# A change to a kernel

A Trainium2 kernel in raw Bass. Each change is traced through the code before it is run; then its result is given, and at the end why.

## The inputs

From the reference program:

~~~python
D_MODEL = 1024
BATCH = 1
SEQ = 256
DEPTH = 1
CHUNK = 64
EPS = 1e-6
ATTN_HEAD_DIM = 64
ATTN_WIDTH = D_MODEL // 2
ATTN_HEADS = ATTN_WIDTH // ATTN_HEAD_DIM
LEFT_CHUNKS = 8
BAND = (LEFT_CHUNKS + 1) * CHUNK
REL_CLIP = 128
N_REL = 2 * REL_CLIP + 1
DN_HEAD_DIM = 128
DN_WIDTH = D_MODEL - ATTN_WIDTH
DN_HEADS = DN_WIDTH // DN_HEAD_DIM
CONV_WIDTH = 4
MIX_WIDTH = ATTN_WIDTH + DN_WIDTH
IN_PROJ_WIDTH = 3 * ATTN_WIDTH + 4 * DN_WIDTH + 2 * DN_HEADS
PEER_HEADS = 8
PEER_KEY_DIM = 256
PEER_HALF = PEER_KEY_DIM // 2
N_KEYS = 128
N_EXPERTS = N_KEYS * N_KEYS
PEER_TOPK = 16
PEER_BLOCK = 128
HG_HEADS = 8
HG_DK = 128
HG_DV = 128
HG_KEY_WIDTH = HG_HEADS * HG_DK
HG_WIDTH = HG_HEADS * HG_DV
SB_HEADS = 16
SB_DH = 64
SB_WIDTH = SB_HEADS * SB_DH
SB_BLOCK = 128
FF_HIDDEN = (8 * D_MODEL + 3 * 256 - 1) // (3 * 256) * 256
IN_SPLITS = (HG_KEY_WIDTH, HG_KEY_WIDTH, HG_WIDTH, HG_WIDTH, SB_WIDTH, SB_WIDTH, SB_WIDTH, D_MODEL, D_MODEL)
IN_WIDTH = sum(IN_SPLITS)
def setup_inputs(seed=0):
    out = dict(first_inputs(seed))
    for name, value in second_inputs(seed + 1).items():
        if name != "x":
            out[name + "_2"] = value
    return out
def setup_inputs(seed=0):
    import zlib
    import numpy as np
    out = dict(_drawn_inputs(seed))
    spreads = {}
    factors = {'norm1_gain': 5.356,
     'attn_q_gain': 8.0,
     'attn_k_gain': 8.0,
     'attn_out_gain': 23.629,
     'dn_a_log': 3.118,
     'dn_out_gain': 7.685,
     'norm2_gain': 10.959,
     'peer_query_gain': 13.057,
     'norm1_gain_2': 3.928,
     'hg_out_norm_2': 107.8,
     'sb_q_norm_2': 40.235,
     'sb_k_norm_2': 36.854,
     'norm2_gain_2': 14.806}
    for name, (base, spread) in spreads.items():
        noise = np.random.default_rng([zlib.crc32(name.encode()), seed]).standard_normal(out[name].shape)
        drawn = base * np.exp(spread * noise) if base else spread * noise
        out[name] = jnp.asarray(drawn.astype(out[name].dtype))
    for name, factor in factors.items():
        out[name] = (out[name] * factor).astype(out[name].dtype)
    return out
~~~

## The kernel

This version passes the check below. Parts that the changes do not touch are left out, as marked.

~~~python
from contextlib import ExitStack
import concourse.bass as bass
from concourse import mybir
F32 = mybir.dt.float32
F32R = mybir.dt.float32r
U32 = mybir.dt.uint32
ALU = mybir.AluOpType
ACT = mybir.ActivationFunctionType
AX = mybir.AxisListType.X
P = 128
D = 1024
KT = D // P
S = 256
TT = S // P
EPS = 1e-6
NEG = -1e30
SLOTS = 4
# ... lines 18 to 22 left out
O_CONST = 0
O_GATE2 = 1536
O_X_HI = O_GATE2 + D
O_X_LO = O_X_HI + KT * S
# ... lines 27 to 34 left out
class Stream:
    def __init__(self, ring, landed, lo_ready, turned):
        self.ring, self.landed, self.lo_ready, self.turned = ring, landed, lo_ready, turned
        self.segments, self.count, self.issued, self.units, self.mods = [], 0, 0, 0, 0
    def add(self, count, source, cols, turned=False):
# ... lines 40 to 53 left out
    def load(self, sp, n, rounds, j, seg):
        start, _, source, cols, _, _, _ = seg
        if n >= SLOTS:
            for s0, count, _, _, used, per, unit0 in self.segments:
                if s0 <= n - SLOTS < s0 + count:
                    sp.wait_ge(used, rounds * (per * SLOTS) + (unit0 + per * (n - SLOTS - s0 + 1)))
        dst = self.ring[:, (n % SLOTS) * SLOT:(n % SLOTS + 1) * SLOT].rearrange("p (k n) -> p k n", n=cols)
        sp.dma_start(dst, source(rounds, j)).then_inc(self.landed[n % SLOTS], 16)
    def issue(self, sp, upto):
        for seg in self.segments:
            start, count = seg[0], seg[1]
            lo, hi = max(self.issued, start), min(upto, start + count)
# ... lines 66 to 80 left out
class Steps:
    def __init__(self, eng, sem, done=0):
        self.eng, self.sem, self.done = eng, sem, done
# ... lines 84 to 87 left out
class Pieces:
    def __init__(self, pieces):
        self.pieces = pieces
# ... lines 91 to 93 left out
        _, k, tokens = key
        return self.piece(k)[:, k if k < 2 else (k + 2) % 4, tokens]
def build(nc, A, out):
    with ExitStack() as ctx:
# ... lines 98 to 100 left out
        ps = ctx.enter_context(nc.psum_tensor("ps", [P, 8, 512], F32))
        psf = ps[:, :, :].rearrange("p b n -> p (b n)")
# ... lines 103 to 106 left out
        rel_ext = nc.dram_tensor("rel_ext", (8, 384), F32, kind="Internal").ap()
        stage_sems = []
        def lasting_sem(name):
            return ctx.enter_context(nc.semaphore(name))
        def sem(name):
            stage_sems.append(nc.alloc_semaphore(name))
            return stage_sems[-1]
# ... lines 114 to 117 left out
        def at(off, *shape):
            n = 1
            for s in shape:
                n *= s
            v = lead[:, off:off + n] if off < O_R else mem[:, off - O_R:off - O_R + n]
            if len(shape) == 2:
                v = v.rearrange("p (a b) -> p a b", b=shape[1])
            elif len(shape) == 3:
                v = v.rearrange("p (a b c) -> p a b c", b=shape[1], c=shape[2])
            return v
        def wide(ap, n):
            return ap.unsqueeze(2).to_broadcast([ap.shape[0], ap.shape[1], n])
        ident = at(O_CONST, P)
        ones = at(O_CONST + 128, P)
# ... lines 132 to 139 left out
        tiny = at(O_CONST + 1160, 160)
        gain_cols = at(O_CONST + 1320, 4, KT)
        norm_scale, norm_shift = at(O_CONST + 1352, KT), at(O_CONST + 1360, KT)
# ... lines 143 to 155 left out
        x_hi, x_lo = atr(O_X_HI, KT, S), atr(O_X_LO, KT, S)
        w_hi, w_lo = ([atr(o, BUFFERS, UNIT)[:, i, :] for i in range(BUFFERS)] for o in (O_W_HI, O_W_LO))
        landed = [lasting_sem(f"landed{i}") for i in range(SLOTS)]
        hi_ready, lo_ready = lasting_sem("hi_ready"), lasting_sem("lo_ready")
        unit_used, mod_used = lasting_sem("unit_used"), lasting_sem("mod_tile_used")
# ... lines 161 to 198 left out
        n_wo = st.add(4, row_chunks(A["w_o_2"][0]), D)
        n_ffi = st.add(22, column_chunks(A["w_ffn_in_2"][0], 0), 512)
        n_ffo = st.add(11, row_chunks(A["w_ffn_out_2"][0]), D)
        def split_hi(act, n, g, u, rounds):
            if u == 0:
                act.wait_ge(landed[n % SLOTS], rounds * 16 + st.landed_value(n))
            act.wait_ge(unit_used, rounds * (UPC * SLOTS) + (g + 1))
            act.copy(w_hi[g % BUFFERS], st.words(n, u * UNIT, UNIT)).then_inc(hi_ready, 1)
        def split_lo(dve, n, g, u, rounds):
            dve.wait_ge(hi_ready, rounds * (UPC * SLOTS) + (g + 1))
            dve.tensor_tensor(w_lo[g % BUFFERS], st.words(n, u * UNIT, UNIT), w_hi[g % BUFFERS].bitcast(F32),
                              ALU.subtract).then_inc(lo_ready, 1)
        def await_unit(pe, g, rounds):
            pe.wait_ge(lo_ready, rounds * (UPC * SLOTS) + (g + 1))
# ... lines 213 to 217 left out
        def product_group(pe, c, g, rounds, kind, left, norm=None):
# ... lines 219 to 234 left out
        def split_groups(eng, split, at_unit, seg, groups, evacuate, beside=None, done=0, last=True):
# ... lines 236 to 248 left out
        def hi_groups(act, seg, groups, evacuate, done=0):
            split_groups(act, split_hi, 4, seg, groups, evacuate, done=done)
        def lo_groups(dve, seg, groups, evacuate, done=0):
            split_groups(dve, split_lo, 3, seg, groups, evacuate, done=done)
        def norm_his(act, norm, seg, early=1):
# ... lines 254 to 260 left out
        def norm_los(dve, norm, seg, early=1):
# ... lines 262 to 270 left out
        def transposes(pe, pairs):
            for o, i in pairs:
                last = pe.transpose(o, i, ident[0:i.shape[0], 0:i.shape[0]])
            return last
        def turn_rows(pe, rows, s_t, b0=0):
            for q in range(4):
                transposes(pe, [(psf[:, b0 * 512 + (k * TT + tt) * P:b0 * 512 + (k * TT + tt + 1) * P],
                                 rows[:, tt, k * P:(k + 1) * P])
                                for k in (2 * q, 2 * q + 1) for tt in range(TT)]).then_inc(s_t, 1)
        def turned_hi(act, s_t, s_hi, b0=0, o_hi=O_X_HI):
            for q in range(4):
                act.wait_ge(s_t, b0 + q + 1)
                act.copy(atr(o_hi, KT * S)[:, q * 512:(q + 1) * 512], ps[:, b0 + q, :]).then_inc(s_hi, 1)
        def turned_lo(dve, s_hi, s_lo, b0=0, o_hi=O_X_HI, o_lo=O_X_LO):
            for q in range(4):
                dve.wait_ge(s_hi, b0 + q + 1)
                hi, lo = (atr(o, KT * S)[:, q * 512:(q + 1) * 512] for o in (o_hi, o_lo))
                dve.tensor_tensor(lo, ps[:, b0 + q, :], hi.bitcast(F32), ALU.subtract).then_inc(s_lo, 1)
        x = at(O_R, TT, D)
        O_MODS = O_R + TT * D
        O_S = O_MODS + 6 * D
# ... lines 292 to 295 left out
        O_P1 = O_S + 3 * D
# ... lines 297 to 306 left out
        O_B = O_A + TT * D
# ... lines 308 to 319 left out
        s_fill = [lasting_sem(f"fill_loaded{i}") for i in range(FILLS)]
        gate_turned = at(O_R + 4 * D, P)[0:KT]
        s_mod = lasting_sem("mod_tile_done")
# ... lines 323 to 358 left out
        def norm_roots(act, rows, src, s_sq, s_src=None):
            for tt in range(TT):
                if s_src is not None:
                    act.wait_ge(s_src, tt + 1)
                act.activation(rows[:, tt, :], src[:, tt, :], ACT.Square, accum_out=tiny[:, tt:tt + 1]).then_inc(s_sq, 1)
            act.wait_ge(s_sq, TT)
            return act.activation(tiny[:, 2:4], tiny[:, 0:2], ACT.Sqrt, bias=eps, scale=1.0 / D)
        def load_roots(act):
            act.activation(tiny[:, 6:7], eps, ACT.Sqrt)
        class Norm:
            def __init__(self, tag, rows, src, scale, shift=None, full=None, bank0=4):
                self.bank0 = bank0
                self.rows, self.src, self.scale, self.shift, self.full = rows, src, scale, shift, full
                (self.s_inv, self.s_h, self.s_t, self.s_full, self.s_hi, self.s_lo) = (sem(f"{tag}_{n}") for n in (
                    "inverse", "rows", "transposed", "full", "hi", "lo"))
            def inverse(self, dve):
                dve.reciprocal(tiny[:, 4:6], tiny[:, 2:4]).then_inc(self.s_inv, 1)
                dve.wait_ge(self.s_inv, 1)
                dve.tensor_scalar(self.rows[:, 0, :], self.src[:, 0, :], tiny[:, 4:5], None, ALU.mult).then_inc(self.s_h, 1)
            def other_row(self, act):
                act.wait_ge(self.s_inv, 1)
                act.activation(self.rows[:, 1, :], self.src[:, 1, :], ACT.Identity, scale=tiny[:, 5:6]).then_inc(self.s_h, 1)
            def turn(self, pe):
                pe.wait_ge(self.s_h, TT)
                turn_rows(pe, self.rows, self.s_t, self.bank0)
            def bank(self, k):
                return ps[:, self.bank0 + k // 2, k % 2 * S:(k % 2 + 1) * S]
            def hi(self, act, q):
                act.wait_ge(self.s_t, q + 1)
                for k in (2 * q, 2 * q + 1):
                    act.activation(x_hi[:, k, :], self.bank(k), ACT.Identity, scale=self.scale[:, k:k + 1],
                                   bias=0.0 if self.shift is None else self.shift[:, k:k + 1]).then_inc(self.s_hi, 1)
            def lo(self, dve, q):
                dve.wait_ge(self.s_hi, 2 * q + 2)
                ks = (2 * q, 2 * q + 1)
                if self.shift is None:
                    for k in ks:
                        dve.scalar_tensor_tensor(out=x_lo[:, k, :], in0=self.bank(k), scalar=self.scale[:, k:k + 1],
                                                 in1=x_hi[:, k, :].bitcast(F32), op0=ALU.mult,
                                                 op1=ALU.subtract).then_inc(self.s_lo, 1)
                    return
                for k in ks:
                    dve.tensor_scalar(self.full[:, k, :], self.bank(k), self.scale[:, k:k + 1], self.shift[:, k:k + 1],
                                      ALU.mult, ALU.add).then_inc(self.s_full, 1)
                for k in ks:
                    dve.wait_ge(self.s_full, k + 1)
                    dve.tensor_tensor(x_lo[:, k, :], self.full[:, k, :], x_hi[:, k, :].bitcast(F32), ALU.subtract)\
# ... lines 406 to 411 stand in the diff
                self.turned, self.first = turned, first
                self.s_out, self.s_col = sem(f"{tag}_turned_out"), sem(f"{tag}_columns")
            def turn_out(self, act):
                for q in range(4):
                    act.wait_ge(self.s_t, q + 1)
                    act.copy(self.turned[:, 2 * q:2 * q + 2, :].rearrange("p k t -> p (k t)"), ps[:, self.bank0 + q, :])\
                        .then_inc(self.s_out, 1)
            def columns(self, act, k):
                act.wait_ge(mod_used, 2 * k + 2)
                act.activation(self.shift[:, k:k + 1], mod_cols[:, k:k + 1], ACT.Identity, bias=mod_bias[:, k:k + 1])
                act.activation(self.scale[:, k:k + 1], mod_cols[:, KT + k:KT + k + 1], ACT.Identity,
                               scale=gain_cols[:, 0, k:k + 1], bias=self.first[:, k:k + 1]).then_inc(self.s_col, 1)
            def parts(self, act, k):
                act.wait_ge(self.s_out, k // 2 + 1)
                act.wait_ge(self.s_col, k + 1)
                for o, s in ((x_hi, self.s_hi), (self.full, self.s_full)):
                    act.activation(o[:, k, :], self.turned[:, k, :], ACT.Identity, scale=self.scale[:, k:k + 1],
                                   bias=self.shift[:, k:k + 1]).then_inc(s, 1)
            def low_part(self, dve, k):
                dve.wait_ge(self.s_hi, k + 1)
                dve.wait_ge(self.s_full, k + 1)
                dve.tensor_tensor(x_lo[:, k, :], self.full[:, k, :], x_hi[:, k, :].bitcast(F32), ALU.subtract)\
                    .then_inc(self.s_lo, 1)
        class Turn:
            def __init__(self, tag, rows):
                self.rows = rows
                self.s_t, self.s_hi, self.s_lo = (sem(f"{tag}_{n}") for n in ("transposed", "hi", "lo"))
            def inverse(self, dve):
                pass
            def other_row(self, act):
                pass
            def turn(self, pe):
                turn_rows(pe, self.rows, self.s_t, 4)
            def pair(self, v, q):
                return v[:, 2 * q:2 * q + 2, :].rearrange("p k t -> p (k t)")
            def hi(self, act, q):
                act.wait_ge(self.s_t, q + 1)
                act.copy(self.pair(x_hi, q), ps[:, 4 + q, :]).then_inc(self.s_hi, 1)
            def lo(self, dve, q):
                dve.wait_ge(self.s_hi, q + 1)
                dve.tensor_tensor(self.pair(x_lo, q), ps[:, 4 + q, :], self.pair(x_hi, q).bitcast(F32), ALU.subtract)\
                    .then_inc(self.s_lo, 1)
            def await_k(self, pe, k):
                pe.wait_ge(self.s_lo, k // 2 + 1)
        AHEAD = 4
        s_c, s_x, s_csil, s_ba_in, s_cols = (sem(n) for n in ("c_loaded", "x_loaded", "c_silu", "w_ba_loaded", "cols_loaded"))
        s_const, s_gain, s_pool = lasting_sem("constants"), lasting_sem("gains_loaded"), sem("pool_steps")
        s_xsq, s_xstd, s_first = sem("x_squares"), sem("x_std"), sem("scale_base")
        HA, DA = 8, 64
# ... lines 461 to 471 left out
        (s_par, s_ext, s_ext_out, s_bias, s_sq, s_sum, s_std, s_inv) = (sem("att_" + n) for n in (
# ... lines 473 to 481 left out
        WIDE = SLOT // UNIT
# ... lines 483 to 485 left out
        with nc.Block() as block:
# ... lines 487 to 503 left out
            def _(pool):
# ... lines 505 to 520 left out
                for blk in range(2):
                    src = bass.AP(rel_ext.tensor, 1 + P * blk, [[1, P], [384, HA], [1, P]])
                    pool.dma_start(bias_r[:, :, blk * P:(blk + 1) * P], src).then_inc(s_bias, 16)
# ... lines 524 to 578 left out
            def out_of(b, c):
                bank = ps[:, 2 * (c % WIDE) + b, :]
# ... lines 581 to 586 left out
            def _(dve):
                def mods(k):
                    dve.wait_ge(landed[n_ada[k] % SLOTS], st.landed_value(n_ada[k]))
# ... lines 590 to 623 left out
                def inverse_std(first):
                    dve.wait_ge(s_std, 1 + first // HA)
                    step(dve.reciprocal(by_head(64, first), by_head(32, first)))
                    if first == 0:
                        step(dve.tensor_scalar(by_head(64, 0), by_head(64, 0), DA ** -0.5, None, ALU.mult))
                        dve.sem_inc(s_inv, 1)
# ... lines 630 to 665 left out
            def _(act):
                act.dma_start(taps_rows, A["dn_conv_w"][0].rearrange("i (t c) -> (i t) c", c=P)).then_inc(s_taps, 16)
                act.dma_start(mod_bias, A["b_ada"]).then_inc(s_cols, 16)
                for i, name in enumerate(("norm1_gain", "norm2_gain", "norm1_gain_2", "norm2_gain_2")):
                    act.dma_start(gain_cols[:, i, :], A[name]).then_inc(s_cols if i == 0 else s_gain, 16)
# ... lines 671 to 686 left out
                act.copy(ba_hi, w_ba).then_inc(s_bah, 1)
                def empty(b, c):
                    act.copy(*out_of(b, c)).then_inc(s_bank_a, 1)
# ... lines 690 to 706 left out
                for s in range(3 * KT):
# ... lines 708 to 733 left out
                    elif s in (17, 18):
                        act.wait_ge(s_inv, 1)
# ... lines 736 to 748 left out
        def level_masks(pool, masks, levels, sem_steps, flip):
            step = Steps(pool, sem_steps)
            step(pool.memset(masks, 0.0))
            for i in range(levels):
# ... lines 753 to 755 left out
                lo = 0 if flip else s_
# ... lines 757 to 791 left out
        with nc.Block() as block:
# ... lines 793 to 864 left out
            def _(act):
# ... lines 866 to 895 left out
                for i in range(2):
                    act.wait_ge(s_ln, i + 1)
                    act.activation(qk_roots[:, i, :], qk_roots[:, i, :], ACT.Exp, scale=-0.5).then_inc(s_root, 1)
# ... lines 899 to 975 left out
        O_C = O_B + 512
# ... lines 977 to 992 left out
        with nc.Block() as block:
# ... lines 994 to 1024 left out
            def _(dve):
# ... lines 1026 to 1047 left out
                dve.tensor_tensor(AT, psf[:, 1024:2048].rearrange("p (u t) -> p u t", t=P), DT, ALU.mult).then_inc(s_L, 1)
# ... lines 1049 to 1067 left out
        s_C, s_xp, s_xe, s_y, s_T, s_gz, s_diag = (sem("inv_" + n) for n in (
# ... lines 1069 to 1072 left out
        with nc.Block() as block:
# ... lines 1074 to 1091 left out
            def _(pe):
# ... lines 1093 to 1128 left out
                pe.wait_ge(s_diag, 2)
# ... lines 1130 to 1162 left out
            def _(act):
                act.activation(conv[:, 8:12, :], conv[:, 8:12, :], ACT.Silu).then_inc(s_silu, 1)
                act.copy(gate_row, ps[:, 7, :]).then_inc(s_silu, 1)
                for i in range(1, 6):
                    for a in range(2):
# ... lines 1168 to 1170 left out
                        act.copy(XC[:, 4 * a:4 * a + 4, :], ps[:, a, 0:256].rearrange("p (u t) -> p u t", t=HP)).then_inc(s_xe, 1)
                    if i == 1:
                        for tt in range(TT):
                            act.activation(at(O_C + 8 * 1024 + 128, 512), mix[:, tt, 0:512], ACT.Square,
                                           accum_out=tiny[:, 128 + tt:129 + tt]).then_inc(s_osq, 1)
                            act.wait_ge(s_osq, tt + 1)
                        act.activation(tiny[:, 130:132], tiny[:, 128:130], ACT.Sqrt, bias=eps, scale=1.0 / 512).then_inc(s_ostd, 1)
                    else:
                        act.wait_ge(s_vt, 1)
                        for u in (2 * i - 4, 2 * i - 3):
                            one = act.activation(vb[:, u, :], psf[:, 3072 + u * P:3072 + (u + 1) * P], ACT.Identity,
                                                 scale=beta_[:, u:u + 1])
                        one.then_inc(s_vb, 1)
                act.wait_ge(s_xp, 11)
                act.copy(XL[0:HP, :, :], ps[0:HP, 0, :].rearrange("p (u t) -> p u t", t=HP)).then_inc(s_xe, 1)
                for rows, cols in ends:
                    act.copy(TI_all[rows, :, cols], TI[rows, :, :]).then_inc(s_diag, 1)
                act.wait_ge(s_w, 1)
                act.copy(wT, ps[:, 2, :].rearrange("p (u t) -> p u t", t=P)).then_inc(s_wT, 1)
                act.wait_ge(s_st, 1)
                act.copy(state, ps[:, 3, :].rearrange("p (u t) -> p u t", t=P)).then_inc(s_ste, 1)
                load_roots(act)
                for tt in range(TT):
                    act.wait_ge(s_oe, tt + 1)
                    for u in range(4 * tt, 4 * tt + 4):
                        one = act.activation(at(O_C + u * P, P), mix[:, tt, 512 + u % 4 * P:512 + (u % 4 + 1) * P], ACT.Square,
                                             accum_out=tiny[:, u:u + 1])
                    one.then_inc(s_osq2, 1)
                    act.wait_ge(s_osq2, tt + 1)
                    act.activation(tiny[:, 8 + 4 * tt:12 + 4 * tt], tiny[:, 4 * tt:4 * tt + 4], ACT.Sqrt, bias=eps,
                                   scale=1.0 / P).then_inc(s_std, 1)
                act.wait_ge(s_gb, 1)
                for h in range(2):
                    act.copy(gate1[:, h * 512:(h + 1) * 512], ps[:, h, :])
            @block.vector
            def _(dve):
                step = Steps(dve, s_dv)
                for i in range(6):
                    for a in range(2):
# ... lines 1210 to 1214 left out
                        dve.tensor_tensor(v, v, w, ALU.subtract)
                        v = half_columns(flat_half(TI, a), i, 1)
                        dve.tensor_tensor(v, v, half_columns(ps[:, 4 + a, 0:256], i, 1), ALU.subtract).then_inc(s_T, 1)
                    fill_mods(dve, PE_SUMS[1] + i, PE_SUMS[1] + i + 1)
                    if i == 2:
                        dve.wait_ge(s_ostd, 1)
                        step(dve.reciprocal(tiny[:, 132:134], tiny[:, 130:132]))
                    if i in (3, 4):
                        v = mix[:, i - 3, 0:512]
                        dve.scalar_tensor_tensor(out=v, in0=v, scalar=tiny[:, 129 + i:130 + i], in1=att_gain,
# ... lines 1225 to 1239 left out
                dve.tensor_tensor(vnew[:, HD:U, :], vnew[:, HD:U, :], ps[:, 4, :].rearrange("p (u t) -> p u t", t=P),
                                  ALU.subtract).then_inc(s_vn, 1)
                dve.wait_ge(s_gz, 1)
                for tt in range(TT):
                    if tt:
                        dve.wait_ge(s_o, 2)
                        dve.tensor_copy(o[:, 1, :], ps[:, 6, :]).then_inc(s_oe, 1)
                    dve.wait_ge(s_std, tt + 1)
                    step(dve.reciprocal(tiny[:, 16 + 4 * tt:20 + 4 * tt], tiny[:, 8 + 4 * tt:12 + 4 * tt]))
                    for hd in range(HD):
# ... lines 1250 to 1256 stand in the diff
            with nc.Block() as block:
                @block.sync
                def _(sp):
                    st.issue(sp, upto)
                    if last:
                        last(sp)
                @block.tensor
                def _(pe):
                    def half(i, tt):
                        k, c = divmod(i, 2)
                        return three(pe, ps[:, 2 * tt + c, :], [a[:, k, tt * P:(tt + 1) * P] for a in left],
                                     [w[(g0 + i) % BUFFERS] for w in (w_hi, w_lo)], k == 0, k == units // 2 - 1)
                    if turn:
                        turn.turn(pe)
                    for i in range(units - 4):
                        if turn and i % 2 == 0:
                            turn.await_k(pe, i // 2)
# ... lines 1274 to 1277 left out
                        half(i, 1).then_inc(unit_used, 1)
                    for i in range(units - 4, units):
                        if turn and i % 2 == 0:
                            turn.await_k(pe, i // 2)
                        await_unit(pe, g0 + i, 0)
                        mm = half(i, 0)
# ... lines 1284 to 1289 stand in the diff
                        norm_his(act, turn, seg)
                    for i in range(AHEAD if turn else 0, units):
                        split_hi(act, n0 + i // UPC, g0 + i, i % UPC, 0)
                    if act_after:
                        act_after(act)
                @block.vector
                def _(dve):
# ... lines 1297 to 1299 left out
                    if turn:
                        norm_los(dve, turn, seg)
                    for i in range(AHEAD if turn else 0, units):
                        split_lo(dve, n0 + i // UPC, g0 + i, i % UPC, 0)
                        if beside:
                            beside(dve, i)
                    for tt in range(TT):
# ... lines 1307 to 1310 left out
                        dve_part(dve, step, tt)
        def product_rows(tt, j=0):
            return psf[:, j * 2048 + tt * D:j * 2048 + (tt + 1) * D]
        O_TMP = O_C
        s_xsum, s_xsq = sem("x1_rows"), sem("x1_squares")
        def add_mix(dve, step, tt):
            step(dve.tensor_tensor(at(O_TMP + tt * D, D), product_rows(tt), gate1, ALU.mult))
            dve.tensor_tensor(x[:, tt, :], x[:, tt, :], at(O_TMP + tt * D, D), ALU.add).then_inc(s_xsum, 1)
        def sum_roots(act):
# ... lines 1320 to 1325 stand in the diff
            elif i == 12:
                cols = mod_cols[:, 3 * KT:5 * KT]
                dve.wait_ge(s_mod, 3 * KT)
                dve.tensor_tensor(cols, cols, mod_bias[:, 3 * KT:5 * KT], ALU.add).then_inc(s_cols, 1)
            elif i == 13:
                dve.wait_ge(s_gain, 48)
                dve.wait_ge(s_cols, 1)
                dve.tensor_copy(norm_shift, mod_cols[:, 3 * KT:4 * KT])
# ... lines 1334 to 1340 stand in the diff
        acts = at(O_R, P, S)
        CLEAR = 83
        O_Q = O_R + CLEAR * S
        qT = at(O_Q - 2 * NH * S, 2 * NH, S)
        qrows = at(O_Q, TT, NH * KD)
# ... lines 1346 to 1358 left out
        part_of = at(O_M + 4096, 2, P)
        part_u = at(O_M + 4352, 2, P)
        assert O_M + 4608 <= O_R + P * S
        pickT = at(O_PICKS, 3, S)
        (s_ld, s_qa, s_qv, s_sq, s_std, s_qn, s_kt, s_kto, s_t, s_tv, s_ta, s_sc, s_scv, s_sca, s_dv) = (
# ... lines 1364 to 1370 stand in the diff
                nc.clear_and_free_semaphores(first_sems)
            @block.sync
            def _(sp):
                sp.dma_start(x_spill, at(O_R, TT * D)).then_inc(s_sp, 16)
                sp.dma_start(keys[:, 0, :], A["peer_sub_keys_1"][0]).then_inc(s_ld, 16)
                sp.dma_start(keys[:, 1, :], A["peer_sub_keys_2"][0]).then_inc(s_ld, 16)
                sp.dma_start(q_gain, A["peer_query_gain"].to_broadcast([P, KD])).then_inc(s_ld, 16)
                st.issue(sp, n_down[0] + SLOTS)
                sp.wait_ge(s_sp, 16)
            @block.tensor
            def _(pe):
                norm2.turn(pe)
                for c in range(4):
# ... lines 1384 to 1386 left out
                    product_group(pe, c, n_query[1] + KT * c, 0, "t", (x_hi, x_lo), norm2)
# ... lines 1388 to 1391 left out
                for b in range(8):
# ... lines 1393 to 1399 left out
                    transposes(pe, [(ps[:, b, (u % 2) * S + tt * P:(u % 2) * S + (tt + 1) * P],
                                     qrows[:, tt, u * P:(u + 1) * P])
                                    for u in (2 * b, 2 * b + 1) for tt in range(TT)]).then_inc(s_t, 1)
# ... lines 1403 to 1412 left out
            def _(dve):
                step = Steps(dve, s_dv)
                def scale(c):
                    dve.wait_ge(s_std, c + 1)
                    inv = tiny[:, 64 + 4 * c:68 + 4 * c]
                    step(dve.reciprocal(inv, tiny[:, 32 + 4 * c:36 + 4 * c]))
# ... lines 1419 to 1424 left out
                def beside(c, u):
# ... lines 1426 to 1430 left out
                split_groups(dve, split_lo, 3, n_query, 4, lambda c: dve.tensor_copy(
                    qrows[:, 0, c * 512:(c + 1) * 512], ps[:, c % 2 * 4, :]).then_inc(s_qv, 1), beside, AHEAD)
# ... lines 1433 to 1435 left out
                for b in range(0, 8, 2):
                    dve.wait_ge(s_t, b + 1)
# ... lines 1438 to 1442 left out
            def _(act):
                def roots(c):
                    act.wait_ge(s_qa, c + 1)
                    act.wait_ge(s_qv, c + 1)
                    for i in range(4):
                        tt, hd, n = i // 2, 2 * c + i % 2, 4 * c + i
                        act.activation(at(O_Q - 4096 + n * KD, KD), qrows[:, tt, hd * KD:(hd + 1) * KD], ACT.Square,
                                       accum_out=tiny[:, n:n + 1]).then_inc(s_sq, 1)
                    act.wait_ge(s_sq, 4 * c + 4)
                    act.activation(tiny[:, 32 + 4 * c:36 + 4 * c], tiny[:, 4 * c:4 * c + 4], ACT.Sqrt, bias=eps,
                                   scale=1.0 / KD).then_inc(s_std, 1)
                def beside(c, u):
                    if c and u == 6:
                        roots(c - 1)
                norm_his(act, norm2, n_query)
                split_groups(act, split_hi, 4, n_query, 4, lambda c: act.copy(
                    qrows[:, 1, c * 512:(c + 1) * 512], ps[:, c % 2 * 4 + 1, :]).then_inc(s_qa, 1), beside, AHEAD)
                roots(3)
                for b in range(1, 8, 2):
                    act.wait_ge(s_t, b + 1)
                    act.copy(qT[:, 2 * b:2 * b + 2, :], ps[:, b, :].rearrange("p (a t) -> p a t", t=S)).then_inc(s_ta, 1)
                for b in range(1, 8, 2):
                    act.wait_ge(s_sc, b + 1)
                    act.copy(score[:, 4 * b:4 * b + 4, :], ps[:, b, :].rearrange("p (a t) -> p a t", t=P)).then_inc(s_sca, 1)
# ... lines 1467 to 1477 left out
        (s_G, s_st, s_route, s_dv, s_e, s_gn, s_t, s_pt, s_o1, s_o2, s_gm, s_ge) = (sem("experts_" + n) for n in (
# ... lines 1479 to 1483 left out
        (s_xsum, s_xsq, s_ld, s_rd0, s_rd1, s_pr, s_ah, s_al, s_rows, s_udv) = (sem("up_" + n) for n in (
            "x_rows", "x_squares", "x_loaded", "acts_loaded0", "acts_loaded1", "weights", "weights_hi", "weights_lo",
            "rows_done", "steps"))
        s_rd = (s_rd0, s_rd1)
        s_late, s_gate, s_gt, s_gtc, s_grow = (sem(n) for n in (
            "late_tiles_loaded", "gate_column", "gate_turned", "gate_turned_out", "gate2_row"))
# ... lines 1490 to 1495 stand in the diff
        with nc.Block() as block:
            @block.gpsimd
            def _(pool):
                nc.clear_and_free_semaphores(query_sems)
                store_gate(pool)
                load_gate(pool, gate2)
            @block.sync
            def _(sp):
# ... lines 1504 to 1511 left out
                st.issue(sp, n_in2a[0] + SLOTS)
            @block.tensor
            def _(pe):
# ... lines 1515 to 1523 left out
                for c in range(DG):
                    if c >= 2:
                        pe.wait_ge(s_G, c - 1)
                    for k in range(KT):
# ... lines 1528 to 1530 left out
                        for m in range(4):
                            ms = slice(m * P, (m + 1) * P)
                            for i, (a, b) in enumerate(((0, 0), (0, 1), (1, 0))):
                                mm = pe.matmul(ps[:, c % 2 * 2 + m // 2, m % 2 * S:(m % 2 + 1) * S], parts[a][:, ms],
                                               (x_hi, x_lo)[b][:, k, :], start=k == 0 and i == 0 and m % 2 == 0,
                                               stop=k == KT - 1 and i == 2, skip_group_check=True)
                        mm.then_inc(unit_used, 1)
                        if u == KT * GATE0 - 2:
                            pe.wait_ge(s_gn, 1)
                            transposes(pe, [(psf[:, 2048 + (i * TT + tt) * P:2048 + (i * TT + tt + 1) * P],
                                             pickT[:, i, tt * P:(tt + 1) * P])
                                            for i in range(3) for tt in range(TT)]).then_inc(s_t, 1)
# ... lines 1543 to 1557 left out
                    if i == 8 * 29:
                        pe.wait_ge(s_gate, 1)
                        transposes(pe, [(ps[0:KT, 0, 0:P], mod_cols[:, 5 * KT:6 * KT])]).then_inc(s_gt, 1)
                for i in range(2 * P - 4, 2 * P):
                    await_unit(pe, g1 + i, 0)
                    mm = half(i, 0)
# ... lines 1564 to 1569 stand in the diff
                    act.wait_ge(unit_used, used_value(g0 + KT * c + 7))
                    if c:
                        act.wait_ge(s_st, 16 * c)
                    act.activation(staged, psf[:, c % 2 * 1024:(c % 2 + 1) * 1024], ACT.Gelu).then_inc(s_G, 1)
                def store(c):
                    act.wait_ge(s_G, c + 1)
# ... lines 1576 to 1580 left out
                def weights_hi(q):
# ... lines 1582 to 1584 left out
                    act.copy(a_hi[q], got[q % 2]).then_inc(s_ah, 1)
                def gate_out(b):
                    act.wait_ge(s_gm, b + 1)
                    act.copy(G[:, :, b * GT:(b + 1) * GT],
# ... lines 1589 to 1619 left out
                norm_roots(act, h, x, s_xsq, s_xsum)
            @block.vector
            def _(dve):
# ... lines 1623 to 1696 left out
                def weights_lo(q):
                    dve.wait_ge(s_ah, q + 1)
                    dve.tensor_tensor(a_lo[q], got[q % 2], a_hi[q].bitcast(F32), ALU.subtract).then_inc(s_al, 1)
                route = routing()
                for u in range(KT * DG):
# ... lines 1702 to 1710 left out
                    if u == KT * GATE0 - 3:
                        dve.wait_ge(s_e, 1)
                        g3 = pickT[:, 2, :].rearrange("p (a j) -> p a j", j=TOP)
                        step(dve.tensor_reduce(tiny[:, 0:16], g3, AX, ALU.add))
                        step(dve.reciprocal(tiny[:, 16:32], tiny[:, 0:16]))
                        dve.tensor_tensor(g3, g3, wide(tiny[:, 16:32], TOP), ALU.mult).then_inc(s_gn, 1)
                    if u == KT * GATE0 + 1:
                        dve.wait_ge(s_t, 1)
                        dve.tensor_copy(at(O_PICKS, 3 * S), psf[:, 2048:2048 + 3 * S]).then_inc(s_pt, 1)
# ... lines 1720 to 1743 left out
                for tt in range(TT):
# ... lines 1745 to 1748 left out
                    step(dve.tensor_tensor(x[:, tt, :], psf[:, 2048 + tt * D:2048 + (tt + 1) * D], gate2, ALU.mult))
                    dve.tensor_tensor(x[:, tt, :], x[:, tt, :], x_back[:, tt, :], ALU.add).then_inc(s_xsum, 1)
        O_F = O_R + TT * D
        qfT = at(O_F, 16, S)
        O_P2 = O_F + 16 * S
# ... lines 1754 to 1760 stand in the diff
        ZB = len(Z)
        cum = Z[0]
        kx = at(O_W + 3 * NB, HH, S)
        sT = at(O_W + 4 * NB, 2 * HH, P)
        cross = at(O_W + 5 * NB, HH, P)
# ... lines 1766 to 1775 left out
        std2 = tiny[:, 64:128]
# ... lines 1777 to 1783 left out
        mixed = at(O_W, TT, D)
# ... lines 1785 to 1788 left out
        norm_hg = Norm("hg_out", p2[:, :, 0:D], None, hg_col, bank0=0)
# ... lines 1790 to 1804 left out
        with nc.Block() as block:
# ... lines 1806 to 1808 left out
            def _(sp):
# ... lines 1810 to 1813 left out
                st.issue(sp, n_sbo[0] + SLOTS)
# ... lines 1815 to 1820 left out
            def _(pe):
# ... lines 1822 to 1872 left out
                def turn(j):
                    if j == 0:
                        pe.wait_ge(s_oc, 2)
                        pe.wait_ge(s_qkn, 4)
                    elif j == 1:
                        pe.wait_ge(s_zc, 1)
                    else:
                        pe.wait_ge(s_df, j - 1)
                    if j == 3:
                        pe.wait_ge(s_hc, 1)
                    for b in range(4):
                        pairs = []
                        for u in (2 * b, 2 * b + 1):
                            col = (2 + u // GH) * D + j * GW + u % GH * SD
                            pairs += [(ps[0:SD, 4 + b, (u % 2) * S + tt * P:(u % 2) * S + (tt + 1) * P],
                                       p2[:, tt, col:col + SD]) for tt in range(TT)]
                        transposes(pe, pairs).then_inc(s_tr, 1)
# ... lines 1890 to 1995 left out
            def _(dve):
# ... lines 1997 to 1999 left out
                def inputs(u):
                    if u == 6:
# ... lines 2002 to 2006 left out
                        dve.tensor_tensor(lbT[:, 1, :], lbT[:, 1, :], lbT[:, 2, :], ALU.subtract).then_inc(s_lm, 1)
# ... lines 2008 to 2031 left out
                def exponents(i, part):
# ... lines 2033 to 2039 left out
                    if part == 0:
                        dve.tensor_tensor(e[:, :, 1, :], c[:, :, 1, :], ref, ALU.subtract).then_inc(s_d, 1)
                    else:
                        dve.tensor_tensor(e[:, :, 0, :], ref, c[:, :, 0, :], ALU.subtract).then_inc(s_d, 1)
                def scale(i, part):
# ... lines 2045 to 2147 left out
                for v in range(V_S, V_W):
# ... lines 2149 to 2154 left out
                    elif s == 3:
                        dve.wait_ge(s_m, 9)
                        dve.tensor_copy(cross, psf[:, 2048:3072].rearrange("p (u t) -> p u t", t=P)).then_inc(s_cross, 1)
                    elif s == 5:
                        dve.wait_ge(s_o, 1)
                        dve.tensor_copy(p2[:, 0, 0:D], psf[:, 2048:3072]).then_inc(s_oc, 1)
# ... lines 2161 to 2215 left out
            def _(act):
                def unit(v):
                    split_hi(act, n0 + v // UPC, g0 + v, v % UPC, 0)
                def empty(c):
                    col = 512 * P2_BLOCK[c - G_V]
                    act.wait_ge(unit_used, used_value(g0 + KT * c + 7))
                    act.copy(p2[:, :, col:col + 512], ps[:, c % 2 * 2:c % 2 * 2 + 2, :]).then_inc(s_bank_a, 1)
# ... lines 2223 to 2240 left out
                def out_squares():
# ... lines 2242 to 2249 left out
                    act.activation(tiny[:, 16:32], tiny[:, 0:16], ACT.Sqrt, bias=eps, scale=1.0 / P).then_inc(s_ostd, 1)
                def take_qk(j):
                    for b in (1, 3):
                        act.wait_ge(s_tr, 4 * j + b + 1)
                        v = ps[0:SD, 4 + b, :].rearrange("p (a t) -> p a t", t=S)
                        if b == 1:
                            act.wait_ge(s_col, 1)
                            for a in range(2):
                                one = act.activation(qkT[j % 2][:, 2 + a, :], v[:, a, :], ACT.Identity,
                                                     scale=qk_col[:, 2, 4 * j + 2 + a:4 * j + 3 + a])
# ... lines 2260 to 2267 left out
                def exp_part(j):
                    act.wait_ge(s_abs, j + 1)
                    act.activation(spl[j % 2], spl[j % 2], ACT.Exp, scale=-1.0).then_inc(s_exp, 1)
                def log_part(j):
                    act.wait_ge(s_exp, j + 1)
                    act.activation(spl[j % 2], spl[j % 2], ACT.Ln, bias=1.0).then_inc(s_sln, 1)
# ... lines 2274 to 2277 left out
                for v in range(AHEAD, V_H):
                    unit(v)
                    c = v // KT - 1
                    if v % KT == 4 and 0 <= c < G_V:
                        act.wait_ge(unit_used, used_value(g0 + KT * c + 7))
                        act.copy(*qf_out(1, c)).then_inc(s_bank_a, 1)
# ... lines 2284 to 2286 left out
                for v in range(V_H, V_S):
# ... lines 2288 to 2296 left out
                    elif r == 6 and i == 7:
                        act.wait_ge(s_sum, 4)
                        act.activation(std2, tiny[:, 0:64], ACT.Sqrt, bias=eps, scale=1.0 / SD).then_inc(s_std, 1)
                for v in range(V_S, V_W):
# ... lines 2301 to 2307 left out
                    elif s == 5:
                        act.wait_ge(s_o, 1)
                        act.copy(p2[:, 1, 0:D], psf[:, 3072:4096]).then_inc(s_oc, 1)
# ... lines 2311 to 2343 left out
                for q in range(4):
                    norm_hg.hi(act, q)
# ... lines 2346 to 2360 left out
        def mix_hg(dve, step):
            for tt in range(TT):
                step(dve.tensor_tensor(mixed[:, tt, :], product_rows(tt), p2[:, tt, 5 * D:6 * D], ALU.mult))
        def add_sb(dve, step, tt):
            step(dve.tensor_tensor(at(O_W + 2048, D), product_rows(tt), p2[:, tt, 6 * D:7 * D], ALU.mult))
            step(dve.tensor_tensor(mixed[:, tt, :], mixed[:, tt, :], at(O_W + 2048, D), ALU.add))
# ... lines 2367 to 2376 stand in the diff
        s_ga, s_prod, s_fh, s_fl = (sem("ff_" + n) for n in ("gate", "hidden", "hidden_hi", "hidden_lo"))
        s_rows, s_res, s_out = sem("ff_out_rows_done"), sem("result"), sem("stored")
        GA = FT // 4
        FG = 2 * FT // 4
        FU = 2 * FT
        n_o, g_o = n_ffo
        with nc.Block() as block:
# ... lines 2384 to 2391 left out
            def _(pe):
                norm4.turn(pe)
                for c in range(FG):
# ... lines 2395 to 2399 left out
                    product_group(pe, c, n_ffi[1] + KT * c, 0, "f", (x_hi, x_lo), norm4)
# ... lines 2401 to 2419 left out
            def _(act):
# ... lines 2421 to 2427 left out
                def high(c):
# ... lines 2429 to 2431 left out
                    act.copy(ff_hi.piece(t), ff[:, t:t + n, :]).then_inc(s_fh, 1)
# ... lines 2433 to 2439 left out
            def _(dve):
# ... lines 2441 to 2453 left out
                def low_part(c):
                    t, n, _ = tiles(c)
                    dve.wait_ge(s_fh, c - GA + 1)
                    dve.tensor_tensor(ff_lo.piece(t), ff[:, t:t + n, :], ff_hi.piece(t).bitcast(F32),
                                      ALU.subtract).then_inc(s_fl, 1)
# ... lines 2459 to 2480 left out
def kernel(**inputs):
# ... lines 2482 to 2486 left out
    for name in NAMES:
# ... lines 2488 to 2503 left out
        A[name] = nc.dram_tensor(f"in_{name}", a.shape, mybir.dt.from_np(a.dtype), kind="ExternalInput").ap()
# ... lines 2505 to 2508 left out
~~~

## The check

Each version is built for the chip and then run in the instruction-level simulator with its race detector on. The run must end, and the outputs must be finite and agree with the reference within bounds. A version can fail by a data race, a semaphore race, a deadlock, NaN or inf, wrong values, a read of memory that it has not written, or a refusal by the build. The simulator fills memory that was never written with NaN and refuses most reads of bytes that still belong to an earlier tile.

## Change 1, to the kernel above

~~~diff
--- before.py
+++ after.py
@@ -406,6 +406,53 @@
                         .then_inc(self.s_lo, 1)
             def await_k(self, pe, k):
                 pe.wait_ge(self.s_lo, k + 1)
+        class LateNorm(Norm):
+            def __init__(self, tag, src, scale, shift, full, bank0, spread):
+                self.bank0, self.src, self.scale, self.shift, self.full = bank0, src, scale, shift, full
+                self.diag, self.by_token = spread, ps[:, (bank0 + 4) % 8, 0:S]
+                self.s_t = lasting_sem(f"{tag}_transposed")
+            def signals(self, tag):
+                (self.s_inv, self.s_diag, self.s_spread, self.s_row, self.s_full, self.s_hi, self.s_lo) = (
+                    sem(f"{tag}_{n}") for n in ("inverse", "diagonal", "spread", "spread_out", "full", "hi", "lo"))
+            def turn_early(self, pe, s_src):
+                for tt in range(TT):
+                    pe.wait_ge(s_src, tt + 1)
+                    last = transposes(pe, [(psf[:, self.bank0 * 512 + (k * TT + tt) * P:self.bank0 * 512 + (k * TT + tt + 1) * P],
+                                            self.src[:, tt, k * P:(k + 1) * P]) for k in range(KT)])
+                last.then_inc(self.s_t, 1)
+            def inverse(self, dve):
+                dve.reciprocal(tiny[:, 4:6], tiny[:, 2:4]).then_inc(self.s_inv, 1)
+                dve.wait_ge(self.s_inv, 1)
+                for tt in range(TT):
+                    one = dve.tensor_scalar(self.diag[:, tt * P:(tt + 1) * P], ident, tiny[:, 4 + tt:5 + tt], None, ALU.mult)
+                one.then_inc(self.s_diag, 1)
+            def other_row(self, act):
+                act.wait_ge(self.s_spread, 1)
+                act.copy(self.diag, self.by_token).then_inc(self.s_row, 1)
+            def turn(self, pe):
+                pe.wait_ge(self.s_diag, 1)
+                pe.matmul(self.by_token, ones, self.diag, start=True, stop=True).then_inc(self.s_spread, 1)
+            def hi(self, act, q):
+                for k in (2 * q, 2 * q + 1):
+                    act.wait_ge(self.s_full, k + 1)
+                    act.activation(x_hi[:, k, :], self.full[:, k, :], ACT.Identity,
+                                   bias=0.0 if self.shift is None else self.shift[:, k:k + 1]).then_inc(self.s_hi, 1)
+            def lo(self, dve, q):
+                if q == 0:
+                    dve.wait_ge(self.s_t, 1)
+                    dve.wait_ge(self.s_row, 1)
+                for k in (2 * q, 2 * q + 1):
+                    dve.scalar_tensor_tensor(out=self.full[:, k, :], in0=self.bank(k), scalar=self.scale[:, k:k + 1],
+                                             in1=self.diag, op0=ALU.mult, op1=ALU.mult).then_inc(self.s_full, 1)
+                for k in (2 * q, 2 * q + 1):
+                    dve.wait_ge(self.s_hi, k + 1)
+                    if self.shift is None:
+                        dve.tensor_tensor(x_lo[:, k, :], self.full[:, k, :], x_hi[:, k, :].bitcast(F32), ALU.subtract)\
+                            .then_inc(self.s_lo, 1)
+                    else:
+                        dve.scalar_tensor_tensor(out=x_lo[:, k, :], in0=self.full[:, k, :], scalar=self.shift[:, k:k + 1],
+                                                 in1=x_hi[:, k, :].bitcast(F32), op0=ALU.add,
+                                                 op1=ALU.subtract).then_inc(self.s_lo, 1)
         class FirstNorm(Norm):
             def __init__(self, tag, rows, src, scale, shift, full, turned, first):
                 super().__init__(tag, rows, src, scale, shift, full)
@@ -1250,7 +1297,7 @@
                         v, z = (a[:, tt, hd * P:(hd + 1) * P] for a in (o, zsil))
                         dve.scalar_tensor_tensor(out=v, in0=v, scalar=tiny[:, 16 + 4 * tt + hd:17 + 4 * tt + hd], in1=z,
                                                  op0=ALU.mult, op1=ALU.mult)
-        def rows_stage(tag, seg, chunks, upto, left, dve_part, turn=None, act_after=None, first=None, last=None, beside=None):
+        def rows_stage(tag, seg, chunks, upto, left, dve_part, turn=None, act_after=None, first=None, last=None, beside=None, pe_after=None):
             s_steps, s_rows = sem(f"{tag}_steps"), sem(f"{tag}_rows_done")
             units = UPC * chunks
             n0, g0 = seg
@@ -1284,6 +1331,8 @@
                     mm.then_inc(s_rows, 1)
                     for i in range(units - 4, units):
                         half(i, 1).then_inc(unit_used, 1)
+                    if pe_after:
+                        pe_after(pe)
                 @block.scalar
                 def _(act):
                     if turn:
@@ -1320,6 +1369,7 @@
             load_roots(act)
             norm_roots(act, h, x, s_xsq, s_xsum)
         s_cols = sem("mods_added")
+        norm2 = LateNorm("norm2", x, norm_scale, norm_shift, at(O_P1, KT, S), 4, at(O_C + 2 * D, S))
         def mods_beside_rows(dve, i):
             if i in (5, 7, 9):
                 fill_mods(dve, TAIL_SUMS + (i - 5) // 2, TAIL_SUMS + (i - 3) // 2)
@@ -1334,7 +1384,7 @@
                 dve.scalar_tensor_tensor(out=norm_scale, in0=mod_cols[:, 4 * KT:5 * KT], scalar=1.0, in1=gain_cols[:, 1, :],
                                          op0=ALU.add, op1=ALU.mult)
         rows_stage("w_out", n_wout, 4, n_query[0] + SLOTS, (x_hi, x_lo), add_mix, Turn("mix1", mix), sum_roots,
-                   beside=mods_beside_rows)
+                   pe_after=lambda pe: norm2.turn_early(pe, s_xsum), beside=mods_beside_rows)
         first_sems = retired()
         s_sp = sem("x_stored")
         NH, KD, NK, TOP = 8, 256, 128, 16
@@ -1364,7 +1414,7 @@
             sem("query_" + n) for n in (
                 "params", "rows_act", "rows_dve", "squares", "std", "normed", "keys_transposed", "keysT", "transposed",
                 "qT_dve", "qT_act", "scores", "scores_dve", "scores_act", "steps"))
-        norm2 = Norm("norm2", h, x, norm_scale, norm_shift, at(O_P1, KT, S))
+        norm2.signals("norm2")
         with nc.Block() as block:
             @block.gpsimd
             def _(pool):
@@ -1490,6 +1540,7 @@
         x_back = at(O_R + TT * D, TT, D)
         got = [at(o, 1024) for o in (O_ONE, O_ST)]
         UG = P // 4
+        norm3 = LateNorm("norm1_2", x, gain_cols[:, 2, :], None, h.rearrange("p a d -> p (a d)").rearrange("p (k t) -> p k t", t=S), 0, at(O_S, S))
         expert_sems = retired()
         a_hi, a_lo = ([atr(first, 1024)] + [atr(rest + q % 2 * 1024, 1024) for q in range(1, UG)]
                       for first, rest in ((O_ONE + 1024, O_X_HI), (O_PICKS, O_X_LO)))
@@ -1564,6 +1615,7 @@
                 mm.then_inc(s_rows, 1)
                 for i in range(2 * P - 4, 2 * P):
                     half(i, 1).then_inc(unit_used, 1)
+                norm3.turn_early(pe, s_xsum)
             @block.scalar
             def _(act):
                 def gelu(c):
@@ -1754,7 +1806,7 @@
         N_P2 = 7 * D
         p2 = at(O_P2, TT, N_P2)
         O_W = O_P2 + TT * N_P2
-        norm3 = Norm("norm1_2", h, x, gain_cols[:, 2, :])
+        norm3.signals("norm1_2")
         HH = 8
         NB = HH * S
         Z = [at(o, HH, S) for o in (O_W, O_W + NB, O_W + 2 * NB, O_W + 6 * NB + 128)]
@@ -2367,10 +2419,13 @@
         rows_stage("w_sb", n_sbo, 4, n_wo[0] + SLOTS, (x_hi, x_lo), add_sb, Turn("heads", p2[:, :, 2 * D:3 * D]),
                    first=mix_hg)
         s_xsum, s_xsq = sem("x3_rows"), sem("x3_squares")
+        norm4 = LateNorm("norm2_2", x, gain_cols[:, 3, :], None,
+                         h.rearrange("p a d -> p (a d)").rearrange("p (k t) -> p k t", t=S), 4, at(O_S, S))
         def add_wo(dve, step, tt):
             dve.tensor_tensor(x[:, tt, :], x[:, tt, :], product_rows(tt), ALU.add).then_inc(s_xsum, 1)
-        rows_stage("w_o", n_wo, 4, n_ffi[0] + SLOTS, (x_hi, x_lo), add_wo, Turn("mixed_rows", mixed), sum_roots)
-        norm4 = Norm("norm2_2", h, x, gain_cols[:, 3, :])
+        rows_stage("w_o", n_wo, 4, n_ffi[0] + SLOTS, (x_hi, x_lo), add_wo, Turn("mixed_rows", mixed), sum_roots,
+                   pe_after=lambda pe: norm4.turn_early(pe, s_xsum))
+        norm4.signals("norm2_2")
         ff = at(O_F, FT, S)
         ff_hi, ff_lo = (Pieces([atr(O_F + i * FT * S + t * S, min(t + 2, 4), S) for t in (0,) + tuple(range(2, FT, 4))])
                         for i in (1, 2))
~~~

### Trace

1. Diff in order.
 - New class `LateNorm`: `turn_early` transposes raw rows of `src` into banks `bank0..bank0+3`. `inverse` writes a diagonal, `turn` multiplies `ones` by it into bank `(bank0 + 4) % 8`, `other_row` copies that over `diag`, and `lo`/`hi` form `full`, `x_hi`, `x_lo`. It adds seven stage semaphores and a lasting `s_t`.
 - `rows_stage` gains `pe_after`, run last on PE.
 - `norm2`: bank0 4, full at `O_P1`, diag at `O_C + 2 * D`, turned in the `w_out` stage.
 - `norm3`: bank0 0, full on `h`, diag at `O_S`, turned at the end of the expert block. The former `Norm("norm1_2", ...)` took the default `bank0=4`.
 - `norm4`: bank0 4, full on `h`, diag at `O_S`, turned in the `w_o` stage.

2. Arithmetic of `LateNorm`. `diag[p, tt*128+p] = inv[p, tt]`. `matmul(by_token, ones, diag)` sums over partitions, so every row holds inv by token over 256 columns. `full = bank(k) * scale * inv`, `x_hi = full + shift`, and `x_lo = (full + shift) - x_hi`. With no shift the bias is 0.0 and the plain subtract is used. The values are right. Each `scalar_tensor_tensor` has one PSUM input (`bank(k)`) and one SBUF input (`diag`), which is legal on VectorE.

3. Signals for k = 0, 1. DVE waits `s_t >= 1` and `s_row >= 1`, then raises `s_full` to 2. ACT waits `s_full >= 1`, raises `s_hi` to 1, then does the same for 2. DVE waits `s_hi >= 1` and reads its own `full` 0, whose completion ACT has already seen. For k = 7 the waits are `s_full >= 8` and `s_hi >= 8`. `s_lo` rises once per k, which matches the inherited `await_k` wait of `k + 1`. These counts close.

4. Is `diag` overwritten too early? ACT's copy waits `s_spread`, raised by the matmul that read `diag`. That matmul waited `s_diag`, raised by the second of two in-order DVE writes. The reader waits `s_row`. The chain closes.

5. Could the new ACT/DVE order deadlock? ACT's `other_row` needs PE's `turn`, which needs `inverse`; ACT's `hi(q)` now needs the first half of DVE's `lo(q)`. The interleaving with weight splits in `norm_his` and `norm_los` is left out. Nothing printed shows a cycle.

6. `norm2.turn_early`. It waits `s_xsum >= 1`, transposes token tile 0, then waits 2 for tile 1. Product rows are `psf[:, tt * D:...]`, banks 0 to 3, while the targets are banks 4 to 7. The earlier `Turn` contents of those banks were read by `lo` before PE's `await_k`. DVE reads banks 2 and 3 while PE writes 4 onwards, so there is no shared bank. The lambda runs during that `rows_stage` call and sees the right `s_xsum`.

7. Query block. `by_token` is bank 0, and chunk 0 evacuates from `ps[:, c % 2 * 4, :]`, also bank 0. Does the product overwrite it before ACT copies it? PE's first product waits `s_lo >= 1`, which follows `s_row >= 1`. Chunk 0 takes banks 0 and 1, and chunk 1 takes banks 4 and 5. All eight `s_lo` increments were awaited in chunk 0, after the last DVE read of banks 4 to 7. This is ordered.

8. `norm4`. The `w_o` product is in banks 0 to 3 and the transposes are in 4 to 7. The diag at `O_S = O_R + 8192` is dead before the hidden-layer pieces reach it, since PE products await the norm first. The full view of `h` holds 2 * 1024 = 8 * 256 words. ACT's junk squares went there in the previous block.

9. `norm3.turn_early` in the expert block. The up products occupy `psf[:, 2048 + tt * D:...]`, banks 4 to 7, so banks 0 to 3 are the targets. The earlier use of `ps[0:KT, 0, 0:P]` for the gate leads to `gate2`, which DVE multiplies by before it raises `s_xsum`. The gate's reader is in left-out lines, but that dependency places it first. The turn itself looks sound.

10. The next block then starts with raw x in banks 0 to 3: k = 0, 1 in bank 0; 2, 3 in bank 1; 4, 5 in bank 2; 6, 7 in bank 3. Which banks does chunk 0 of the input product use? Its PE lines are left out. The printed evacuation of later chunks is `act.copy(p2[:, :, col:col + 512], ps[:, c % 2 * 2:c % 2 * 2 + 2, :])`, giving banks 0,1 and 2,3. For `product_group`, the printed query consumer puts chunk 0 in banks 0 and 1. The old norm also held its transposes in banks 4 to 7 until each k was consumed, so chunk 0 of a product following k by k belonged in banks 0 to 3. A chunk is 512 columns by 256 tokens, 1024 fp32 per partition, which needs two banks. No diff line alters those products.

11. Running it with `bank0 = 0`:
 - DVE `lo(0)` reads bank 0 for `full` 0 and 1, waits `s_hi >= 1`, and raises `s_lo` to 1.
 - PE passes `await_k(0)`, and once unit 0's `lo_ready` is there it issues chunk 0, k = 0. Bank 0 is free by then, but bank 1 is written too, with a starting matmul.
 - DVE still has to finish k = 1 and enter `lo(1)`, which reads `self.bank(2)` and `self.bank(3)`, both in bank 1. `lo(q)` for q > 0 has no wait towards PE, and PE has none towards `s_full >= 4`.

12. Does anything close it? `await_k` gives only `s_lo >= k + 1`, and k = 0 gives 1. `s_t` orders only the early transposes before the reads. Chunk 1 would be safe, since chunk 0 awaited all eight k; chunk 0's second bank is not. The Trainium skill's PSUM page states that a TensorE write and a VectorE read on one bank and quadrant at once raise a collision and that the hardware does not arbitrate. If PE wins, transposed x for k = 2 is also overwritten by partial sums.

13. `by_token` of `norm3` is bank 4, whose expert product was consumed before the block ended. Its diag at `O_R + 8192` lies inside `p2` (`O_R + 6144` onwards), which value chunks fill only after the norm. Both are harmless.

14. Weighing: `norm2` and `norm4` keep norm and first-chunk banks apart. `norm3` moves its input onto the half of PSUM where the first product appears to accumulate, with only a per-k wait. Left-out PE lines leave some doubt. The forecast is an unordered PE write against DVE reads of bank 1, reported as a data race before wrong values are compared.

Verdict before the run: it fails with a data race (chance of passing: 29 in 100).

### Result

The version failed with a data race.

~~~text
PsumBankConflict: PSUM bank conflict (core 0): DVE READ(ps) and the earlier PE WRITE(ps) both use PSUM bank 1, partitions 0-31, and nothing orders them: the earlier instruction is PE instruction #6285 and engine DVE is only synchronized with PE instructions through #6279.
Prior Instruction I-13123 :  PE Matmult out=[dt.float32@ps_set+512:[[4096, 128], [1, 256]]] in=[dt.float32r@parts0_49_set:[[2048, 128], [1, 256]], dt.float32r@parts3_52_set+128:[[2048, 128], [1, 128]]] start_tensor_calc=False stop_tensor_calc=False tile_size=(128, 128) tile_position=(0, 0) 
Current Instruction I-14906 : DVE TensorScalarPtr out=[dt.float32@mem_set+9728:[[37248, 128], [1, 256]]] in=[dt.float32@ps_set+512:[[4096, 128], [1, 256]], dt.float32@lead_set+1338:[[18944, 128], [1, 1]], dt.float32@mem_set+8192:[[37248, 128], [1, 256]]] op0=AluOpType.mult reverse0=False op1=AluOpType.mult reverse1=False apply_transpose=False is_tensor_scalar_addr=False is_scalar_tensor_tensor=True is_tensor_tensor_scan=False negate_second_output=False  update:S[norm1_2_full]++1
~~~

## Trying a fix

Step 11 found it: `lead_set+1338` is `gain_cols` row 2, k = 2, so DVE reads `ps_set+512`, bank 1, for `norm1_2_full` after PE #6285, synchronized only through #6279. Transposes need banks 4 to 7, written only after both expert row tiles are read.

~~~diff
--- before.py
+++ after.py
@@ -1541,5 +1541,5 @@
         got = [at(o, 1024) for o in (O_ONE, O_ST)]
         UG = P // 4
-        norm3 = LateNorm("norm1_2", x, gain_cols[:, 2, :], None, h.rearrange("p a d -> p (a d)").rearrange("p (k t) -> p k t", t=S), 0, at(O_S, S))
+        norm3 = LateNorm("norm1_2", x, gain_cols[:, 2, :], None, h.rearrange("p a d -> p (a d)").rearrange("p (k t) -> p k t", t=S), 4, at(O_S, S))
         expert_sems = retired()
         a_hi, a_lo = ([atr(first, 1024)] + [atr(rest + q % 2 * 1024, 1024) for q in range(1, UG)]
@@ -1616,4 +1616,5 @@
                 for i in range(2 * P - 4, 2 * P):
                     half(i, 1).then_inc(unit_used, 1)
+                pe.wait_ge(s_xsum, TT)
                 norm3.turn_early(pe, s_xsum)
             @block.scalar
~~~

Banks 4 to 7 were the old norm's and stay clear of chunk 0. The wait for `TT` lets DVE finish reading both product tiles there before any transpose, and PE has issued every product by then, so no cycle appears. `by_token` moves to bank 0, freed through `s_row` and `s_lo` as in the query block. Left-out PE lines that use bank 0 early in the next block, or a later hidden race, are the remaining risk. Chance of passing: 85 in 100.

The patched version passed the check.

The patched version passes the simulator check and was not run on a chip. It cures the fault; the two hunks were tested only together. "Transposes need banks 4 to 7" is too strong: by the ordering rule, banks 0 to 3 would also do if PE waited for all their DVE reads before its first product, though that version was not run. "Stay clear of chunk 0" guessed at left-out PE lines. Given up is the overlap of token tile 0's transposes with DVE's work on tile 1.

## Why change 1 failed

The Trainium skill's PSUM page gives the deciding rule: a PE write and a DVE read of one bank and quadrant must be ordered. It says that a collision is not arbitrated and gives wrong reads, and a late read would find partial sums, so on a chip the kernel could compute wrong values (not run). Before the change, `Norm`'s default `bank0=4` kept the norm's input away from the banks of that first product.

The trace in hindsight. The forecast was right, by the right cause. Steps 10 to 12 decided it. A side remark in step 2 is false: it says that each `scalar_tensor_tensor` has one PSUM input and `diag`, but the one in `lo` that writes `x_lo` reads `self.full` and `x_hi`, both in SBUF. It is legal as well, so the forecast does not change. Step 10 inferred the product's banks from `p2` evacuations and the query consumer; the message confirms a PE write in bank 1, but not the whole layout. Step 12's "Chunk 1 would be safe" rests on chunk 0 awaiting all eight k in left-out lines of `product_group`. Step 5 left the interleaving in `norm_his` and `norm_los` open; the patched version keeps that order and completes, which settles the deadlock doubt in the simulator. The trace named no second fault.

To carry over. When a norm's PSUM input is moved to other banks, compare them with every bank that PE may write while reads of that input are outstanding, here those of the first following product, and check whether the per-k wait covers all remaining reads of those banks, not just the k it names. If the new home still holds an earlier product, check that every part of it in the banks about to be written has been read.
